# A change to a kernel

A Trainium2 kernel in Tile for eight cores. Each change is traced through the code before it is run; then its result is given, and at the end why.

## The inputs

From the reference program:

~~~python
D_MODEL = 1024
BATCH = 1
SEQ = 512
DEPTH = 2
D_MIX = D_MODEL
CONV_DIM = D_MIX // 2
CONV_GROUPS = 8
CONV_WIDTH = 31
GLA_HEADS = 4
GLA_VAL_DIM = D_MIX // 2
GLA_HEAD_V = GLA_VAL_DIM // GLA_HEADS
GLA_KEY_DIM = GLA_VAL_DIM // 2
GLA_HEAD_K = GLA_KEY_DIM // GLA_HEADS
GATE_RANK = 16
GATE_TAU = 16.0
GLA_CHUNK = 64
IN_COLS = 2 * CONV_DIM + 2 * GLA_KEY_DIM + 2 * GLA_VAL_DIM + GATE_RANK
MEM_LEN = 256
X_HEADS = 4
X_HEAD_DIM = D_MODEL // X_HEADS
D_FF = int(math.ceil(8 * D_MODEL / 3 / 256) * 256)
DEEPNORM_ALPHA = (2 * DEPTH) ** 0.25
DEEPNORM_BETA = (8 * DEPTH) ** -0.25
LN_EPS = 1e-5
kernel_name = "hybrid_conv_gla_deepnorm_trunk"
_drawn_inputs = setup_float32
def setup_float32(seed: int = 0) -> dict:
    key = jax.random.key(0)
    ks = jax.random.split(key, 24)
    nrm = lambda k, shape, scale: jax.random.normal(k, shape, jnp.float32) * scale
    gain = lambda k, shape: 1.0 + nrm(k, shape, 0.02)
    L = DEPTH
    return {
        "x": nrm(ks[0], (BATCH, SEQ, D_MODEL), 1.0),
        "mem": nrm(ks[1], (BATCH, MEM_LEN, D_MODEL), 1.0),
        "ln0_g": gain(ks[2], (D_MODEL,)),
        "ln0_b": nrm(ks[3], (D_MODEL,), 0.02),
        "w_in": nrm(ks[4], (L, D_MODEL, IN_COLS), D_MODEL ** -0.5),
        "w_a2": nrm(ks[5], (L, GATE_RANK, GLA_KEY_DIM), GATE_RANK ** -0.5),
        "b_a": nrm(ks[6], (L, GLA_KEY_DIM), 0.01),
        "conv_w": nrm(ks[7], (L, CONV_WIDTH, CONV_DIM), CONV_WIDTH ** -0.5),
        "conv_b": nrm(ks[8], (L, CONV_DIM), 0.02),
        "conv_ln_g": gain(ks[9], (L, CONV_DIM)),
        "conv_ln_b": nrm(ks[10], (L, CONV_DIM), 0.02),
        "gla_norm_g": gain(ks[11], (L, GLA_HEAD_V)),
        "w_mix_out": nrm(ks[12], (L, D_MIX, D_MODEL), DEEPNORM_BETA * D_MIX ** -0.5),
        "ln1_g": gain(ks[13], (L, D_MODEL)),
        "ln1_b": nrm(ks[14], (L, D_MODEL), 0.02),
        "w_xq": nrm(ks[15], (L, D_MODEL, D_MODEL), D_MODEL ** -0.5),
        "w_xkv": jnp.concatenate([
            nrm(ks[16], (L, D_MODEL, D_MODEL), D_MODEL ** -0.5),
            nrm(jax.random.fold_in(ks[16], 1), (L, D_MODEL, D_MODEL), DEEPNORM_BETA * D_MODEL ** -0.5)], axis=-1),
        "w_xo": nrm(ks[17], (L, D_MODEL, D_MODEL), DEEPNORM_BETA * D_MODEL ** -0.5),
        "ln2_g": gain(ks[18], (L, D_MODEL)),
        "ln2_b": nrm(ks[19], (L, D_MODEL), 0.02),
        "w_ffn_in": nrm(ks[20], (L, D_MODEL, 2 * D_FF), D_MODEL ** -0.5),
        "w_ffn_out": nrm(ks[21], (L, D_FF, D_MODEL), DEEPNORM_BETA * D_FF ** -0.5),
        "ln3_g": gain(ks[22], (L, D_MODEL)),
        "ln3_b": nrm(ks[23], (L, D_MODEL), 0.02),
    }
def setup_float32(seed=0):
    import zlib
    import numpy as np
    out = dict(_drawn_inputs(seed))
    spreads = {}
    factors = {'b_a': 8.0, 'conv_b': 6.678, 'conv_ln_g': 24.45, 'conv_ln_b': 24.628, 'gla_norm_g': 21.96}
    for name, (base, spread) in spreads.items():
        noise = np.random.default_rng([zlib.crc32(name.encode()), seed]).standard_normal(out[name].shape)
        drawn = base * np.exp(spread * noise) if base else spread * noise
        out[name] = __import__('jax').numpy.asarray(drawn.astype(out[name].dtype))
    for name, factor in factors.items():
        out[name] = (out[name] * factor).astype(out[name].dtype)
    return out
def setup_inputs():
    return {k: jnp.asarray(v).astype(jnp.bfloat16) for k, v in setup_float32(0).items()}
~~~

## The kernel

This version passes the check below. Parts that the changes do not touch are left out, as marked.

~~~python
from contextlib import ExitStack
import numpy as np
import concourse.bass as bass
import concourse.tile as tile
from concourse import mybir
BF = mybir.dt.bfloat16
F32 = mybir.dt.float32
AF = mybir.ActivationFunctionType
OP = mybir.AluOpType
AX = mybir.AxisListType
G8 = [list(range(8))]
D = 1024
T = 64
KT = 8
L = 2
ALPHA = float((2 * L) ** 0.25)
EPS = 1e-5
TAPS = 31
HALO = 30
FF = 2816
FS = FF // 8
DEPTH = 3
LNEXP = "natural_log_exp_and_others"
SILU = "silu_and_others"
# ... lines 25 to 31 left out
        "mem": (None, "hbm", None),
    }
def kernel(tc, ins, outs):
    nc = tc.nc
# ... lines 36 to 44 stand in the diff
        tc.add_manual_dep(inst.ins, dep.ins.name, mybir.DependencyInfo(cls, mybir.DependencyReason.DATA),
                          reason="order")
    with (
        tc.sbuf_pool(name="wts", bufs=1) as wp,
        tc.sbuf_pool(name="cst", bufs=1) as cp,
        tc.sbuf_pool(name="act", bufs=1) as ap,
        tc.sbuf_pool(name="tmp", bufs=1) as tp,
        tc.psum_pool(name="ps", bufs=8) as pp,
        ExitStack() as stack,
    ):
        stack.enter_context(tc.manual_schedule(engines={mybir.EngineType.PE, mybir.EngineType.Activation,
                                                        mybir.EngineType.DVE, mybir.EngineType.SP}))
        def ps(dtype=F32):
            n = 512 if dtype == F32 else 1024
            return pp.tile([128, n], dtype, tag="ps", name="ps")
        table, act = S.preload_act_table_set, S.activation
        table(LNEXP)
        ident = cp.tile([128, 128], BF, name="ident")
        V.memset(ident[:], 1.0)
        GP.affine_select(ident[:], ident[:], [[-1, 128]], OP.is_equal, 0.0, base=0, channel_multiplier=1)
        ones_d = cp.tile([128, 128], BF, name="ones_d")
        V.memset(ones_d[:], 1.0 / 1024)
        ident2 = cp.tile([128, 64], BF, name="ident2")
        V.memset(ident2[:], 1.0)
        for r in (slice(0, 64), slice(64, 128)):
            GP.affine_select(ident2[r], ident2[r], [[-1, 64]], OP.is_equal, 0.0, base=0, channel_multiplier=1)
        ones_c = cp.tile([128, 128], BF, name="ones_c")
        V.memset(ones_c[:], 1.0 / 512)
        ones_v = cp.tile([128, 128], BF, name="ones_v")
        V.memset(ones_v[:], 1.0 / 128)
        tri = cp.tile([128, 64], F32, name="tri")
        V.memset(tri[:], 1.0)
        for r in (slice(0, 64), slice(64, 128)):
            GP.affine_select(tri[r], tri[r], [[1, 64]], OP.is_ge, 0.0, base=0, channel_multiplier=-1)
# ... lines 79 to 87 stand in the diff
        V.memset(wsrc[:], 0.0)
        def warm(n):
            if n:
# ... lines 91 to 98 stand in the diff
            if gate_on is not None:
                after(i, gate_on, True)
            if len(chain) >= DEPTH:
                after(i, chain[-DEPTH], True)
# ... lines 103 to 106 left out
        rowsA = cp.tile([20, 128], BF, name="rowsA")
# ... lines 108 to 111 left out
            voff[nm] = r0
            r0 += n
        cwr = cp.tile([62, 512], BF, name="cwr")
        nc.scalar.dma_start(cwr[:], ins["conv_w"][:, :, :].rearrange("l w c -> (l w) c"))
# ... lines 116 to 122 stand in the diff
                          ("ln1_b", 16), ("ln2_g", 16), ("ln2_b", 16), ("ln3_g", 16), ("ln3_b", 16)):
                nc.sync.dma_start(rowsB[r0:r0 + n, :], ins[nm][:, :].flatten().rearrange("(a b) -> a b", b=128))
                voff[nm] = 20 + r0
                r0 += n
            nc.sync.dma_start(ltm[:], lt_table[bass.ds(pid, 1), :, :].rearrange("o p j -> (o p) j"))
        W = {}
        def tile_once(key, shape, tag):
            if key not in W:
                W[key] = wp.tile(shape, BF, tag=tag, name=tag)
            return W[key]
        def q_w_in(l):
            src = ins["w_in"][l].rearrange("(k p) c -> p k c", p=128)
            for a, b in ((512, 1024), (0, 512), (2048, 2576), (1024, 1536), (1536, 2048)):
                for k in (0, 4):
                    yield lambda a=a, b=b, k=k: (tile_once(("in", l), [128, KT, 2576], "w_in")[:, k:k + 4, a:b],
                                                 src[:, k:k + 4, a:b])
        def q_mx(l):
            src = ins["w_mix_out"][l].rearrange("(k p) c -> p k c", p=128)
            for k in range(0, KT, 2):
                yield lambda k=k: (tile_once(("mx", l), [128, KT, D], "mx")[:, k:k + 2, :], src[:, k:k + 2, :])
        def q_att(l):
            hd = (pid // 2) * 256
            src = ins["w_xkv"][l].rearrange("(k p) c -> p k c", p=128)
# ... lines 146 to 154 left out
        def q_ffn(l):
            src = ins["w_ffn_in"][l].rearrange("(k p) c -> p k c", p=128)
            for k in range(0, KT, 4):
                for gu in range(2):
                    yield lambda k=k, gu=gu: (tile_once(("fi", l), [128, 2, KT, FS], "wfi")[:, gu, k:k + 4, :],
# ... lines 160 to 164 left out
        def flush(n, gate_on=None):
            for _ in range(n):
                load(*queue.pop(0)(), gate_on)
                gate_on = None
        fr = wp.tile([128, KT * 2576], BF, tag="w_in", name="fr")
        w0 = fr[:, 0:3200].rearrange("p (k c) -> p k c", k=KT)
        snd0 = fr[:, 7296:8832].rearrange("p (s j t) -> p s j t", s=8, j=3)
        pjt = fr[:, 8832:10112].rearrange("p (j t) -> p j t", j=20)
# ... lines 173 to 178 left out
        memr = ap.tile([128, D], BF, tag="payB", name="memr")
        load(memr[:], ins["mem"][0])
        load_rows()
        prm = cp.tile([128, 142], F32, name="prm")
        prb = cp.tile([128, 142], BF, name="prb")
        cwt = cp.tile([128, 4, 62], BF, name="cwt")
        def pvec(nm, l, n, t=None):
            o = voff[nm] + l * n
            return (prm if t is None else t)[:, o:o + n]
        def ln_stats(y, y2, K, ones):
            st, st2 = ps(), ps()
            for k in range(K):
                P.matmul(st[:, 0:T], ones[:], y[:, k, :], start=(k == 0), stop=(k == K - 1))
            for k in range(K):
                P.matmul(st2[:, 0:T], ones[:], y2[:, k, :], start=(k == 0), stop=(k == K - 1))
# ... lines 194 to 205 stand in the diff
            return a.unsqueeze(2).broadcast_to([128, n, T])
        def layer_norm(y, y2, g, b, dst, fill):
            st, st2, m2 = ln_stats(y, y2, KT, ones_d)
# ... lines 209 to 217 stand in the diff
                V.tensor_tensor(z[:, a:a + 4], z[:, a:a + 4], tok(rs[:], 4), OP.mult)
                gate["ln"] = V.tensor_tensor(dst[:, a:a + 4], z[:, a:a + 4], feat(b[:, a:a + 4], 4), OP.add)
        def residual_sum(mm, h):
            y = tp.tile([128, KT, T], BF, tag="y", name="y")
            y2 = tp.tile([128, KT, T], BF, tag="lny2", name="y2")
            for i, o in enumerate(mm):
                s = slice(4 * i, 4 * i + 4)
                V.scalar_tensor_tensor(y[:, s].rearrange("p k t -> p (k t)"), h[:, s].rearrange("p k t -> p (k t)"),
                                       ALPHA, o, OP.mult, OP.add)
                S.activation(y2[:, s].rearrange("p k t -> p (k t)"), y[:, s].rearrange("p k t -> p (k t)"), AF.Square)
            return y, y2
        def residual_norm(mm, h, nm, l, dst, fill):
            y, y2 = residual_sum(mm, h)
            layer_norm(y[:], y2[:], pvec(nm + "_g", l, 8, prb), pvec(nm + "_b", l, 8, prb), dst[:], fill)
        def proj_T(w, x, kh=((0, 1, 2, 3), (4, 5, 6, 7))):
            o = [ps(), ps()]
            for hi, ks in enumerate(kh):
                for b in range(2):
                    for c in range(4):
                        for k in ks:
                            cc = b * 4 + c
                            P.matmul(o[b][:, c * T:(c + 1) * T], w[:, k, cc * 128:(cc + 1) * 128], x[:, k, :],
# ... lines 240 to 244 left out
        def mem_T():
            mt = ps(BF)
            for k in range(KT):
                P.transpose(mt[:, k * 128:(k + 1) * 128], memr[:, k * 128:(k + 1) * 128], ident[:])
            V.tensor_copy(memT[:], mt[:].rearrange("p (k m) -> p k m", k=KT))
        def make_ab(l):
            w, wo = W["kvq", l], W["wo", l]
            A = ap.tile([128, 8, 9 * 128], BF, tag="A", name="A")
            B = ap.tile([128, 8, D], BF, tag="B", name="B")
            AB[l] = A, B
            payA = ap.tile([128, 9, 128], BF, tag="payA", name="payA")
            payB = ap.tile([128, D], BF, tag="payB", name="payB")
            PAY[l] = payA[:].rearrange("p k m -> p (k m)"), payB[:]
# ... lines 258 to 263 stand in the diff
                    j = 2 * s_ + dt
                    for k in range(KT):
# ... lines 266 to 283 stand in the diff
                for k in range(KT):
                    P.matmul(pb[:, dt:dt + 1], w[:, 2, k, dt * 128:(dt + 1) * 128], bb[:, k:k + 1],
                             start=(k == 0), stop=(k == KT - 1))
            bq = tp.tile([128, 2], BF, tag="bq", name="bq")
            V.tensor_scalar(bq[:], pb[:, 0:2], 1.0 / 16, None, OP.mult)
            ao = [ps(), ps()]
            for kk in range(KT):
                for dt in range(2):
                    P.matmul(ao[kk // 4][:, (kk % 4) * 128:(kk % 4 + 1) * 128], wqT[:, dt, kk * 128:(kk + 1) * 128],
# ... lines 293 to 298 stand in the diff
            am = ps()
            for k in range(KT):
                P.matmul(am[:, 0:128], ones_d[:], ag[:, k, :], start=(k == 0), stop=(k == KT - 1))
            for dt in range(2):
                P.matmul(pb[0:1, 128:256], bq[:, dt:dt + 1], kvt[:, dt, :], start=(dt == 0), stop=(dt == 1))
# ... lines 304 to 315 stand in the diff
            with tc.collective(replica_groups=G8, shared_outs=[dst[:]], sems=1, stream="AB"[which]) as cc:
                (recv,) = cc.sems
                cc.remote_dma_broadcast_einops(dst[:], PAY[l][which], remote_sem=recv, repeat="R p f -> S p R f")
                after(cc.last_trigger, behind, False)
                cc.wait_inc(recv, 16, acquire=[dst[:]])
        def mixer(l, h):
            w = W.get(("in", l))
            c4 = lambda a: a.rearrange("p (c t) -> p c t", c=4)
            r3 = lambda a: a.rearrange("p (a t) -> p a t", a=2)
            flat = lambda a: a.rearrange("p a t -> p (a t)")
            par2 = (slice(0, 64), slice(64, 128))
            def cols(o, c0):
                for c in range(4):
                    for k in range(KT):
                        P.matmul(o[:, c * T:(c + 1) * T], w[:, k, c0 + c * 128:c0 + (c + 1) * 128], h[:, k, :],
                                 start=(k == 0), stop=(k == KT - 1))
            aT = tp.tile([16, T], BF, tag="aT", name="aT")
            vv = tp.tile([128, 256], BF, tag="vv", name="vv")
            sc = tp.tile([128, 256], F32, tag="sgc", name="sc")
            ue = tp.tile([128, 4, HALO + T], BF, tag="ue", name="ue")
            pay1 = tp.tile([128, 4, HALO], BF, tag="pay1", name="pay1")
            ga = ap.tile([128, 9, 4 * HALO], BF, tag="ga", name="ga")
            GP.memset(ga[:, 0, :], 0.0)
            b3 = ps()
            zp = ps()
            zs = tp.tile([128, 2, T], F32, tag="zs", name="zs")
            za = tp.tile([128, 2, T], F32, tag="za", name="za")
# ... lines 343 to 385 stand in the diff
                    P.matmul(b3[0:16, 0:T], w0[:, k, 384:400], h[:, k, :], start=(k == 0), stop=(k == KT - 1))
                z_gate()
                gate1()
                mem_T()
                gate2(lambda: None)
                diag_tiles(0)
                build_diag(0, (0, 1), GP)
                build_diag(0, (3,), V)
                yield None
# ... lines 395 to 404 stand in the diff
                    P.transpose(vp[par2[par], t * 128:(t + 1) * 128], pjt[:, 12 + hd, :], ident[:])
                v_src, r_src = vp[:, 0:256], flat(pjt[:, 16:20, :])
                q_src, k_src = pjt[:, 8:10, :], pjt[:, 10:12, :]
# ... lines 408 to 427 stand in the diff
            kd = tp.tile([128, 2, T], BF, tag="kd", name="kd")
# ... lines 429 to 440 stand in the diff
                    P.matmul(at[r, t * T:(t + 1) * T], ke[r, t, :], qe[r, t, :], start=True, stop=True)
            up = ps()
            for r in par2:
                for t in range(2):
                    P.matmul(up[r, t * 128:(t + 1) * 128], kt[r, t * 64:(t + 1) * 64], vv[r, t * 128:(t + 1) * 128],
                             start=True, stop=True)
            p2 = V.tensor_copy(pay2[:, 0:128].bitcast(BF), up[:, 0:256])
            gs = ap.tile([128, 8, 130], F32, tag="rcv", name="gs")
            with tc.collective(replica_groups=G8, shared_outs=[gs[:]], sems=1) as cc:
                (recv,) = cc.sems
# ... lines 451 to 499 stand in the diff
                for j in range(9):
                    for par, r in enumerate(par2):
                        sl = oos[par][:, t * T:(t + 1) * T]
# ... lines 503 to 543 stand in the diff
            mx = tp.tile([128, 2], F32, tag="mx", name="mx")
            pe = tp.tile([128, 2, 256], BF, tag="pe", name="pe")
            sm = tp.tile([128, 2], F32, tag="sm", name="sm")
            dr = tp.tile([128, 2, 128], BF, tag="dr", name="dr")
            pT = tp.tile([128, 2, 2, 128], BF, tag="pT", name="pT")
            sc = [ps(), ps()]
            halfs = (slice(0, 64), slice(64, 128))
            def scores(a):
                for k in range(KT):
                    for half in range(2):
                        r = 4 * half + 2 * a
                        P.matmul(sc[a][halfs[half], 0:256], y[:, k, :], A[:, r:r + 2, k * 128:(k + 1) * 128],
                                 start=(k == 0), stop=False)
# ... lines 557 to 567 stand in the diff
                for half in range(2):
                    r = 4 * half + 2 * a
                    P.matmul(sc[a][halfs[half], 0:256], sd[:], A[0:1, r:r + 2, 1024:1152], start=False, stop=True)
            lc = ps()
            for half in range(2):
                P.matmul(lc[halfs[half], 0:1], rs[0:1, :], one1[:], start=True, stop=True)
            warm(6)
            rc = tp.tile([128, 1], F32, tag="rc", name="rc")
            for a in range(2):
                V.tensor_reduce(mx[:, a:a + 1], sc[a][:, 0:256], AX.X, OP.max)
                if a == 0:
                    V.tensor_copy(rc[:], lc[:, 0:1])
# ... lines 580 to 587 stand in the diff
                             start=True, stop=True)
                S.activation(pT[:, a].rearrange("p i t -> p (i t)"), tq[:, 0:256], AF.Copy)
            h1 = ap.tile([128, KT, T], BF, tag="h1", name="h1")
            V.tensor_tensor(d[:], d[:], feat(pvec("ln1_g", l, 8), KT), OP.mult)
            V.tensor_tensor(d[:], d[:], tok(rs[:], KT), OP.mult)
            V.tensor_tensor(h1[:], d[:], feat(pvec("ln1_b", l, 8), KT), OP.add)
            xo = [ps(), ps()]
            for a in range(2):
                for b in range(2):
                    for c in range(4):
                        for half in range(2):
                            for i in range(2):
                                k = 4 * half + 2 * a + i
                                c0 = (4 * b + c) * 128
                                P.matmul(xo[b][:, c * T:(c + 1) * T], B[:, k, c0:c0 + 128],
                                         pT[:, a, i, halfs[half]], start=(a == 0 and c == 0 and half == 0 and i == 0),
                                         stop=(a == 1 and c == 3 and half == 1 and i == 1))
# ... lines 605 to 608 left out
        def ffn(l, h2, mid, stack2):
            hf = ap.tile([128, 2, 8, 256], BF, tag="hf", name="hf")
            with tc.collective(replica_groups=G8, shared_outs=[hf[:]], sems=2) as cc:
                for b in range(2):
                    cc.remote_dma_broadcast_einops(hf[:, b], h2[:, 4 * b:4 * b + 4].rearrange("p k t -> p (k t)"),
                                                   remote_sem=cc.sems[b], repeat="R p f -> S p R f")
                for b in range(2):
                    cc.wait_inc(cc.sems[b], 16, acquire=[hf[:, b]])
            rcv = ap.tile([128, 2, 8, 256], BF, tag="rcv", name="rcv")
            if l == 0:
                next(mid)
                next(mid)
            else:
                warm(14)
            table(SILU)
            souts = [rcv[:]] + ([AB[1][0][:]] if l == 0 else [])
            cc = stack2.enter_context(tc.collective(replica_groups=G8, shared_outs=souts, sems=1 + len(souts)))
            steps = iter(range(6))
# ... lines 627 to 635 stand in the diff
            wi, wo = W["fi", l], W["fo", l]
            hidb = tp.tile([128, 4, 512], BF, tag="big", name="hid")
            hid = hidb[:, 0:3]
            for i, (c0, n) in enumerate(HT):
                gp, upp = ps(), ps()
                for b, gu, o in ((0, 0, gp), (0, 1, upp), (1, 0, gp), (1, 1, upp)):
                    for k in range(4 * b, 4 * b + 4):
                        P.matmul(o[0:n, :], wi[:, gu, k, c0:c0 + n], hv[:, b, :, k % 4, :],
                                 start=(k == 0), stop=(k == KT - 1))
                    if (b, gu) != (0, 0):
                        step()
                sg = tp.tile([128, 512], BF, tag="sg", name="sg")
                act(sg[0:n, :], gp[0:n, :], AF.Silu)
# ... lines 649 to 655 stand in the diff
                for i, (c0, n) in enumerate(HT):
                    P.matmul(o[:], wo[0:n, i, c * 128:(c + 1) * 128], hid[0:n, i, :], start=(i == 0), stop=(i == 2))
                b = c // 4
                dst, src = snd[:, b, :, c % 4, :], o[:].rearrange("p (s t) -> p s t", s=8)
                if c % 2 == 0:
                    V.tensor_copy(dst, src)
                else:
                    ev = S.activation(dst, src, AF.Copy)
                if c % 4 == 3:
                    cc.remote_dma_broadcast_einops(rcv[:, b], snd[:, b].rearrange("p s c t -> p s (c t)"),
                                                   remote_sem=cc.sems[b], rearrange="R p S f -> S p R f")
            for b in range(2):
                cc.wait_inc(cc.sems[b], 16, acquire=[rcv[:, b]])
            if l == 0:
                cc.wait_inc(cc.sems[2], 16, acquire=[AB[1][0][:]])
            stack2.close()
            if l == 0:
                flush(6, ev)
# ... lines 674 to 684 left out
        dgs = {}
# ... lines 686 to 694 left out
        def build_diag(l, cs, eng, dep=None):
            for c in cs:
                step = 4 if eng is GP else 8
                for t0 in range(0, TAPS, step):
                    n = min(step, TAPS - t0)
                    dst = dgs[l, c][:, t0:t0 + n, :]
                    src = cwt[:, c, l * TAPS + t0:l * TAPS + t0 + n].unsqueeze(2).broadcast_to([128, n, 128])
                    if eng is GP:
                        i = GP.affine_select(dst, src, [[0, n], [-1, 128]], OP.is_equal, 0.0, base=0,
                                             channel_multiplier=1)
                    else:
                        i = V.tensor_tensor(dst, ident[:].unsqueeze(1).broadcast_to([128, n, 128]), src, OP.mult)
                    if dep is not None:
                        after(i, dep, True)
        pvA = ps(BF)
        P.transpose(pvA[:, 0:20], rowsA[:], ident[0:20, 0:20])
        V.tensor_copy(prm[:, 0:20], pvA[:, 0:20])
        S.activation(prb[:, 0:20], pvA[:, 0:20], AF.Copy)
        warm(4)
        zt = tp.tile([64, D], BF, tag="qw", name="zt")
        sq = tp.tile([128, D], F32, tag="big", name="sq")
        s1 = cp.tile([64, 4], F32, name="s1")
        mu, sq_, nm, rs0 = (s1[:, j:j + 1] for j in range(4))
        S.activation(sq[0:64, :], xr[:], AF.Square, accum_out=sq_)
# ... lines 719 to 731 stand in the diff
            for k in range(4):
                P.transpose(xt[b][:, k * T:(k + 1) * T], zt[:, (4 * b + k) * 128:(4 * b + k + 1) * 128], ident[0:64, 0:64])
        for b in range(2):
            sl = slice(4 * b, 4 * b + 4)
            V.tensor_tensor(h[:, sl], xt[b][:, 0:256].rearrange("p (k t) -> p k t", k=4),
                            feat(pvec("ln0_g", 0, 8)[:, sl], 4), OP.mult)
            h0 = V.tensor_tensor(h[:, sl], h[:, sl], feat(pvec("ln0_b", 0, 8, prb)[:, sl], 4), OP.add)
# ... lines 739 to 741 left out
        with tc.collective(replica_groups=G8, shared_outs=[hg[:]], sems=1) as cc:
            (recv,) = cc.sems
            cc.remote_dma_broadcast_einops(hg[:], h[:].rearrange("p k t -> p (k t)"), remote_sem=recv,
                                           repeat="R p f -> S p R f")
            cc.wait_inc(recv, 16, acquire=[hg[:]])
        mix0 = mixer(0, h)
        next(mix0)
        warm(6)
        hv0 = hg[:].rearrange("p r (k t) -> p r k t", k=KT)
        pj = [ps(), ps(), ps()]
        for j in range(3):
            for k in range(KT):
                P.matmul(pj[j][:], w0[:, k, j * 128:(j + 1) * 128], hv0[:, :, k, :], start=(k == 0), stop=(k == KT - 1))
            src = pj[j][:].rearrange("p (s t) -> p s t", s=8)
            if j == 0:
                S.activation(snd0[:, :, 0, :], src, AF.Copy)
# ... lines 758 to 772 stand in the diff
            V.tensor_copy(dst[:, :, 0:2, :], src[:, :, 0, 0:2, :])
            S.activation(dst[:, :, 3:5, :], src[:, :, 1, 0:2, :], AF.Copy)
            V.tensor_copy(dst[0:64, :, 2, :], src[0:64, :, 0, 2, :])
            V.tensor_copy(dst[64:128, :, 2, :], src[64:128, :, 1, 2, :])
            front["pj"] = pjt
        pvC = ps(BF)
        P.transpose(pvC[:, 0:122], rowsB[:], ident[0:122, 0:122])
        V.tensor_copy(prm[:, 20:142], pvC[:, 0:122])
        S.activation(prb[:, 20:142], pvC[:, 0:122], AF.Copy)
# ... lines 782 to 786 left out
        for l in range(L):
            y, y2 = finish(mix0 if l == 0 else mixer(l, h))
            if l == 0:
                flush(3)
# ... lines 791 to 798 left out
        fo = ap.tile([128, D], BF, tag="payB", name="fo")
        ff = ap.tile([64, 2, 8, 512], BF, tag="A", name="ff")
        with tc.collective(replica_groups=G8, shared_outs=[ff[:]], sems=2) as cc:
            for b in range(2):
# ... lines 803 to 809 left out
                cc.remote_dma_broadcast_einops(ff[:, b], fo[0:64, b * 512:(b + 1) * 512], remote_sem=cc.sems[b],
                                               repeat="R p f -> S p R f")
            for b in range(2):
                cc.wait_inc(cc.sems[b], 16, acquire=[ff[:, b]])
# ... lines 814 to 816 left out
~~~

## The check

Each version is built for the chip and then run in the instruction-level simulator with its race detector on. The run must end, and the outputs must be finite and agree with the reference within bounds. A version can fail by a data race, a semaphore race, a deadlock, NaN or inf, wrong values, a read of memory that it has not written, or a refusal by the build. The simulator fills memory that was never written with NaN and refuses most reads of bytes that still belong to an earlier tile. Tile gives a tile its slot at its first write; tiles of one tag take their slots in the order in which the code first writes them, while other ready work may be reordered; a deadlock over slots is found when the kernel is built. The race detector takes semaphore waits and drains, with what follows from them, as order. Queue order serves between TensorE's matmuls and transposes, except in the row-tile case below; on another engine it does not order a compute instruction's write after an earlier compute instruction's read, whatever the distance. It also counts as data races, when nothing orders them, two engines on one PSUM bank and 32-partition quadrant, reads included; two matmuls from different row tiles of one tiling mode into one bank and quadrant; and two Pool instructions in which different Q7 cores both read or both write the same 16 partitions, the cores being counted from each operand's start partition. A wait on an engine's compute instruction covers its earlier compute instructions. Most reads of SBUF or PSUM bytes last written under another tensor's name are refused, padding included.

## Change 1, to the kernel above

~~~diff
--- before.py
+++ after.py
@@ -36,9 +36,11 @@
     V, S, P, GP = nc.vector, nc.scalar, nc.tensor, nc.gpsimd
     out = outs[0]
     pid = nc.partition_id()
-    lt = np.zeros((8, 128, 8), np.float32)
+    lt = np.zeros((8, 128, 16), np.float32)
     for c in range(8):
-        lt[c, :, :c] = 1.0
+        for i in range(8):
+            lt[c, :, i] = 7 - i < c
+        lt[c, :, 8:15] = lt[c, :, 0:7]
     lt_table = nc.inline_tensor(lt, "lt_table")
     def after(inst, dep, sync):
         cls = mybir.DependencyClass.Sync if sync else mybir.DependencyClass.NoSync
@@ -79,9 +81,8 @@
         rst = cp.tile([128, 2, 64], F32, name="rst")
         V.memset(rst[:], 1.0)
         V.memset(rst[:, :, 0:1], 0.0)
-        rst8 = cp.tile([128, 2, 8], F32, name="rst8")
-        V.memset(rst8[:], 1.0)
-        V.memset(rst8[:, :, 0:1], 0.0)
+        zero8 = cp.tile([128, 8], F32, name="zero8")
+        V.memset(zero8[:], 0.0)
         one1 = cp.tile([1, 1], F32, name="one1")
         V.memset(one1[:], 1.0)
         wsrc = cp.tile([128, 512], BF, name="wsrc")
@@ -91,8 +92,6 @@
                 o = ps()
                 for i in range(n):
                     P.matmul(o[:], ones_d[:], wsrc[:], start=(i == 0), stop=(i == n - 1))
-        epsb = cp.tile([128, 1], F32, name="epsb")
-        V.memset(epsb[:], EPS)
         chain = []
         def load(dst, src, gate_on=None):
             i = nc.sync.dma_start(dst, src)
@@ -116,7 +115,7 @@
         wa2 = cp.tile([16, 2, 256], BF, name="wa2")
         nc.scalar.dma_start(wa2[:], ins["w_a2"][:, :, :].rearrange("l r d -> r l d"))
         rowsB = cp.tile([122, 128], BF, name="rowsB")
-        ltm = cp.tile([128, 8], F32, name="ltm")
+        ltm = cp.tile([128, 16], F32, name="ltm")
         def load_rows():
             r0 = 0
             for nm, n in (("conv_b", 8), ("conv_ln_g", 8), ("conv_ln_b", 8), ("gla_norm_g", 2), ("ln1_g", 16),
@@ -194,12 +193,12 @@
             m2 = tp.tile([128, T], F32, tag="m2", name="m2")
             S.activation(m2[:], st[:, 0:T], AF.Square)
             return st, st2, m2
+        def rsqrt(dst, var, power=-0.5):
+            GP.tensor_scalar(dst, var, EPS, power, OP.add, OP.pow)
         def ln_var(st2, m2):
             var = tp.tile([128, T], F32, tag="var", name="var")
             V.tensor_tensor(var[:], st2[:, 0:T], m2[:], OP.subtract)
-            lv = tp.tile([128, T], F32, tag="lv", name="lv")
-            act(lv[:], var[:], AF.Ln, bias=epsb[:])
-            return lv
+            return var
         def tok(a, n):
             return a.unsqueeze(1).broadcast_to([128, n, T])
         def feat(a, n):
@@ -209,9 +208,9 @@
             warm(fill)
             d = tp.tile([128, KT, T], BF, tag="lnd", name="d")
             V.tensor_tensor(d[:], y, tok(st[:, 0:T], KT), OP.subtract)
-            lv = ln_var(st2, m2)
+            var = ln_var(st2, m2)
             rs = tp.tile([128, T], BF, tag="rsb", name="rs")
-            act(rs[:], lv[:], AF.Exp, scale=-0.5)
+            rsqrt(rs[:], var[:])
             z = tp.tile([128, KT, T], BF, tag="lnz", name="z")
             V.tensor_tensor(z[:], d[:], feat(g, KT), OP.mult)
             for a in (0, 4):
@@ -258,6 +257,17 @@
             kvt = tp.tile([128, 4, 128], BF, tag="kvt", name="kvt")
             wqT = tp.tile([128, 2, D], BF, tag="big", name="wqT")
             ag = tp.tile([128, KT, 128], BF, tag="qw", name="ag")
+            tq = [ps(BF), ps(BF)]
+            for dt in range(2):
+                for k in range(KT):
+                    P.transpose(tq[dt][:, k * 128:(k + 1) * 128], w[:, 2, k, dt * 128:(dt + 1) * 128], ident[:])
+            V.tensor_copy(wqT[:, 0], tq[0][:])
+            S.activation(wqT[:, 1], tq[1][:], AF.Copy)
+            bb = tp.tile([128, KT], BF, tag="bb", name="bb")
+            V.tensor_copy(bb[:], pvec("ln1_b", l, 8))
+            g16 = tp.tile([128, KT], F32, tag="g16", name="g16")
+            V.tensor_scalar(g16[:], pvec("ln1_g", l, 8), 1.0 / 16, None, OP.mult)
+            yield
             o = ps()
             for s_ in range(2):
                 for dt in range(2):
@@ -266,18 +276,7 @@
                         P.matmul(o[:, j * 128:(j + 1) * 128], w[:, s_, k, dt * 128:(dt + 1) * 128], memT[:, k, :],
                                  start=(k == 0), stop=(k == KT - 1))
             yield
-            S.activation(kvt[:].rearrange("p j m -> p (j m)"), o[:], AF.Copy)
-            tq = [ps(BF), ps(BF)]
-            for dt in range(2):
-                for k in range(KT):
-                    P.transpose(tq[dt][:, k * 128:(k + 1) * 128], w[:, 2, k, dt * 128:(dt + 1) * 128], ident[:])
-            V.tensor_copy(wqT[:, 0], tq[0][:])
-            yield
-            S.activation(wqT[:, 1], tq[1][:], AF.Copy)
-            bb = tp.tile([128, KT], BF, tag="bb", name="bb")
-            V.tensor_copy(bb[:], pvec("ln1_b", l, 8))
-            g16 = tp.tile([128, KT], F32, tag="g16", name="g16")
-            V.tensor_scalar(g16[:], pvec("ln1_g", l, 8), 1.0 / 16, None, OP.mult)
+            V.tensor_copy(kvt[:].rearrange("p j m -> p (j m)"), o[:])
             yield
             pb = ps()
             for dt in range(2):
@@ -293,6 +292,12 @@
                              kvt[:, dt, :], start=(dt == 0), stop=(dt == 1))
             yield
             for b in range(2):
+                bo = ps()
+                for dt in range(2):
+                    P.matmul(bo[:], kvt[:, 2 + dt, :], wo[:, dt, b * 512:(b + 1) * 512], start=(dt == 0), stop=(dt == 1))
+                S.activation(payB[:, b * 512:(b + 1) * 512], bo[:], AF.Copy)
+            yield
+            for b in range(2):
                 V.tensor_tensor(ag[:, 4 * b:4 * b + 4], ao[b][:].rearrange("p (k m) -> p k m", k=4),
                                 g16[:, 4 * b:4 * b + 4].unsqueeze(2).broadcast_to([128, 4, 128]), OP.mult)
             yield
@@ -304,12 +309,6 @@
             GP.memset(payA[:, 8, :], 0.0)
             V.tensor_tensor(payA[:, 0:8], ag[:], am[:, 0:128].unsqueeze(1).broadcast_to([128, KT, 128]), OP.subtract)
             S.activation(payA[0:1, 8, :], pb[0:1, 128:256], AF.Copy)
-            yield
-            for b in range(2):
-                bo = ps()
-                for dt in range(2):
-                    P.matmul(bo[:], kvt[:, 2 + dt, :], wo[:, dt, b * 512:(b + 1) * 512], start=(dt == 0), stop=(dt == 1))
-                S.activation(payB[:, b * 512:(b + 1) * 512], bo[:], AF.Copy)
             yield
         def send_ab(l, which, behind):
             dst = AB[l][which]
@@ -343,43 +342,45 @@
             gg = tp.tile([128, 2, T], F32, tag="gg", name="gg")
             bc = tp.tile([128, 2, T], F32, tag="bc", name="bc")
             pay2 = tp.tile([128, 130], F32, tag="pay2", name="pay2")
-            bl = pay2[:, 128:130]
+            bl = tp.tile([128, 2], F32, tag="bl", name="bl")
             ee = tp.tile([128, 3, 2, T], F32, tag="ee", name="ee")
             def z_gate():
                 V.tensor_copy(aT[:], b3[0:16, 0:T])
                 for t in range(2):
                     P.matmul(zp[:, t * T:(t + 1) * T], wa2[:, l, t * 128:(t + 1) * 128], aT[:], start=True, stop=True)
             def conv_in(cg, ca, between):
-                V.tensor_scalar(sc[:], cg, -40.0, None, OP.max)
-                act(sc[:], sc[:], AF.Exp, scale=-1.0)
-                act(sc[:], sc[:], AF.Ln, bias=1.0)
-                act(sc[:], sc[:], AF.Exp, scale=-1.0)
+                act(sc[:], cg, AF.Tanh, scale=0.5)
                 between()
-                p1 = V.tensor_tensor(pay1[:], c4(sc[:])[:, :, T - HALO:], c4(ca)[:, :, T - HALO:], OP.mult)
+                V.scalar_tensor_tensor(pay1[:], c4(sc[:])[:, :, T - HALO:], 1.0, c4(ca)[:, :, T - HALO:], OP.add, OP.mult)
                 with tc.collective(replica_groups=G8, shared_outs=[ga[:, 1:9, :]], sems=1) as cc:
                     (recv,) = cc.sems
                     cc.remote_dma_broadcast_einops(ga[:, 1:9, :], flat(pay1[:]), remote_sem=recv,
                                                    repeat="R p f -> S p R f")
+                    ga_sent = cc.last_trigger
                     cc.wait_inc(recv, 16, acquire=[ga[:, 1:9, :]])
-                V.tensor_tensor(ue[:, :, HALO:], c4(sc[:]), c4(ca), OP.mult)
+                V.scalar_tensor_tensor(ue[:, :, HALO:], c4(sc[:]), 1.0, c4(ca), OP.add, OP.mult)
                 if l == 0:
-                    flush(2, p1)
+                    flush(1, ga_sent)
             def gate1():
                 V.tensor_tensor(zs[:], r3(zp[:, 0:128]), feat(pvec("b_a", l, 2), 2), OP.add)
-                S.activation(za[:], zs[:], AF.Abs)
-                act(za[:], za[:], AF.Exp, scale=-1.0)
+                V.tensor_scalar(za[:], zs[:], 0.0, -1.0, OP.abs_max, OP.mult)
+                if l > 0:
+                    table(LNEXP)
+                act(za[:], za[:], AF.Exp)
                 act(za[:], za[:], AF.Ln, bias=1.0)
             def halo():
                 V.tensor_copy(ue[:, :, 0:HALO], ga[:, bass.ds(pid, 1), :].rearrange("p o (c t) -> p (o c) t", c=4))
             def gate2(vcopy):
                 V.scalar_tensor_tensor(gg[:], zs[:], 0.0, za[:], OP.min, OP.subtract)
                 V.tensor_tensor_scan(flat(bc[:]), flat(rst[:]), flat(gg[:]), 0.0, OP.mult, OP.add)
-                V.tensor_scalar(bl, bc[:, :, T - 1], 1.0 / 16, None, OP.mult)
+                V.tensor_scalar(bl[:], bc[:, :, T - 1], 1.0 / 16, None, OP.mult)
                 for t in range(2):
                     act(ee[:, 2, t, :], bc[:, t, :], AF.Exp, scale=-1.0 / 16, bias=bl[:, t:t + 1])
                 vcopy()
                 act(ee[:, 0], bc[:], AF.Exp, scale=1.0 / 16)
                 act(ee[:, 1], bc[:], AF.Exp, scale=-1.0 / 16)
+                act(pay2[:, 128:130], bl[:], AF.Exp)
+                table(SILU)
             if l == 0:
                 warm(4)
                 for k in range(KT):
@@ -395,10 +396,9 @@
                 ab = make_ab(0)
                 next(ab)
                 next(ab)
-                next(ab)
                 gather_front()
                 next(ab)
-                conv_in(flat(pjt[:, 4:8, :]), flat(pjt[:, 0:4, :]), lambda: next(ab))
+                conv_in(flat(pjt[:, 4:8, :]), flat(pjt[:, 0:4, :]), lambda: None)
                 vp = ps(BF)
                 for hd in range(4):
                     t, par = divmod(hd, 2)
@@ -408,20 +408,21 @@
                 S.activation(vv[:], v_src, AF.Copy)
             else:
                 bcg, bca, br, bqk, bv = ps(), ps(), ps(), ps(), ps()
+                cols(bcg, 512)
                 for k in range(KT):
                     P.matmul(b3[0:16, 0:T], w[:, k, 2560:2576], h[:, k, :], start=(k == 0), stop=(k == KT - 1))
-                cols(bcg, 512)
-                z_gate()
                 cols(bca, 0)
-                conv_in(bcg[:, 0:256], bca[:, 0:256], lambda: cols(bqk, 1024))
+                def between():
+                    z_gate()
+                    gate1()
+                conv_in(bcg[:, 0:256], bca[:, 0:256], between)
+                cols(bqk, 1024)
                 for k in range(KT):
                     wv = w[:, k, 1536:2048].rearrange("p (a q e) -> p q a e", a=2, q=2)
                     for par in range(2):
                         P.matmul(bv[par2[par], 0:256], h[:, k, :], wv[:, par], start=(k == 0), stop=(k == KT - 1))
-                cols(br, 2048)
                 v_src, r_src = bv[:, 0:256], br[:, 0:256]
                 q_src, k_src = r3(bqk[:, 0:128]), r3(bqk[:, 128:256])
-                gate1()
                 gate2(lambda: S.activation(vv[:], v_src, AF.Copy))
             qe = tp.tile([128, 2, T], BF, tag="qe", name="qe")
             ke = tp.tile([128, 2, T], BF, tag="ke", name="ke")
@@ -429,12 +430,25 @@
             V.tensor_tensor(kd[:], ee[:, 2], k_src, OP.mult)
             V.scalar_tensor_tensor(qe[:], ee[:, 0], 0.125, q_src, OP.mult, OP.mult)
             V.tensor_tensor(ke[:], ee[:, 1], k_src, OP.mult)
+            cv = ps()
+            def conv(a, e):
+                for i in range(a, e):
+                    c, j = divmod(i, TAPS)
+                    P.matmul(cv[:, c * T:(c + 1) * T], dgs[l, c][:, j, :], ue[:, c, j:j + T],
+                             start=(j == 0), stop=(j == TAPS - 1))
+            if l == 0:
+                next(ab)
+            else:
+                halo()
+                conv(0, 31)
             kp = ps(BF)
             for r in par2:
                 for t in range(2):
                     P.transpose(kp[r, t * 64:(t + 1) * 64], kd[r, t, :], ident[r, r])
             kt = tp.tile([128, 128], BF, tag="kt", name="kt")
             V.tensor_copy(kt[:], kp[:, 0:128])
+            if l > 0:
+                conv(31, 47)
             at = ps()
             for r in par2:
                 for t in range(2):
@@ -451,49 +465,48 @@
                 cc.remote_dma_broadcast_einops(gs[:], pay2[:], remote_sem=recv, repeat="R p f -> S p R f")
                 sent = cc.last_trigger
                 cc.wait_inc(recv, 16, acquire=[gs[:]])
-            halo()
+            if l == 0:
+                halo()
             am = tp.tile([128, 2, T], BF, tag="am", name="am")
             V.tensor_tensor(am[:], r3(at[:, 0:128]), tri[:].unsqueeze(1).broadcast_to([128, 2, T]), OP.mult)
-            if l == 0:
-                flush(2, p2)
+            rg = tp.tile([128, 256], BF, tag="rg", name="rg")
+            if l == 0:
+                act(rg[:], r_src, AF.Silu)
+                flush(1, sent)
                 for _ in ab:
                     pass
                 send_ab(0, 0, sent)
                 send_ab(0, 1, sent)
+                conv(0, 124)
             else:
                 send_ab(1, 1, sent)
-                flush(6, p2)
-            sr = tp.tile([128, 256], F32, tag="sgr", name="sr")
-            V.tensor_scalar(sr[:], r_src, -40.0, None, OP.max)
-            act(sr[:], sr[:], AF.Exp, scale=-1.0)
-            act(sr[:], sr[:], AF.Ln, bias=1.0)
-            act(sr[:], sr[:], AF.Exp, scale=-1.0)
-            rg = tp.tile([128, 256], BF, tag="rg", name="rg")
-            V.tensor_tensor(rg[:], sr[:], r_src, OP.mult)
-            cv = ps()
-            for c in range(4):
-                for j in range(TAPS):
-                    P.matmul(cv[:, c * T:(c + 1) * T], dgs[l, c][:, j, :], ue[:, c, j:j + T],
-                             start=(j == 0), stop=(j == TAPS - 1))
+                flush(6, sent)
+                conv(47, 124)
             bm = tp.tile([128, 2, 8], F32, tag="bm", name="bm")
-            lt2 = ltm[:].unsqueeze(1).broadcast_to([128, 2, 8])
+            lt2 = ltm[:, 8:15].unsqueeze(1).broadcast_to([128, 2, 7])
+            dd = tp.tile([128, 2, 8], F32, tag="dd", name="dd")
             pr = tp.tile([128, 2, 8], F32, tag="pr", name="pr")
             cy = tp.tile([128, 4, T], BF, tag="cy", name="cy")
             cy2 = tp.tile([128, 4, T], BF, tag="cy2", name="cy2")
-            V.tensor_tensor(bm[:], gs[:, :, 128:130].rearrange("p j a -> p a j"), lt2, OP.mult)
-            V.tensor_tensor_scan(flat(pr[:]), flat(rst8[:]), flat(bm[:]), 0.0, OP.mult, OP.add)
-            V.tensor_tensor(bm[:], pr[:, :, 7:8].broadcast_to([128, 2, 8]), pr[:], OP.subtract)
-            act(bm[:], bm[:], AF.Exp)
+            V.memset(dd[:, :, 0:1], 0.0)
+            V.scalar_tensor_tensor(dd[:, :, 1:8], gs[:, 7:0:-1, 128:130].rearrange("p j a -> p a j"), -1.0,
+                                   lt2, OP.add, OP.mult)
+            V.tensor_scalar(dd[:], dd[:], 1.0, None, OP.add)
+            for a in range(2):
+                V.tensor_tensor_scan(pr[:, a, :], dd[:, a, :], zero8[:], 1.0, OP.mult, OP.add)
+            V.tensor_tensor(bm[:], pr[:], ltm[:, 0:8].unsqueeze(1).broadcast_to([128, 2, 8]), OP.mult)
             gy = V.tensor_tensor(cy[:], c4(cv[:, 0:256]), feat(pvec("conv_b", l, 4), 4), OP.add)
             if l == 0:
                 flush(6, gy)
             S.activation(cy2[:], cy[:], AF.Square)
-            V.tensor_tensor(bm[:], bm[:], lt2, OP.mult)
             qw = tp.tile([128, 2, 8, T], BF, tag="qw", name="qw")
             def make_qw(t):
                 V.tensor_tensor(qw[:, t], tok(qe[:, t, :], 8), feat(bm[:, t, :], 8), OP.mult)
             make_qw(0)
             st, st2, m2 = ln_stats(cy, cy2, 4, ones_c)
+            if l > 0:
+                cols(br, 2048)
+                act(rg[:], r_src, AF.Silu)
             gsb = gs[:, :, 0:128].bitcast(BF)
             oos = [ps(), ps()]
             def inter(t):
@@ -503,41 +516,35 @@
                         if j == 0:
                             P.matmul(sl, vv[r, t * 128:(t + 1) * 128], am[r, t, :], start=True, stop=False)
                         else:
-                            P.matmul(sl, gsb[r, j - 1, t * 128:(t + 1) * 128], qw[r, t, j - 1, :],
+                            P.matmul(sl, gsb[r, 8 - j, t * 128:(t + 1) * 128], qw[r, t, j - 1, :],
                                      start=False, stop=(j == 8))
             inter(0)
             cn = tp.tile([128, 4, T], F32, tag="cn", name="cn")
             V.tensor_tensor(cn[:], cy[:], tok(st[:, 0:T], 4), OP.subtract)
-            lv = ln_var(st2, m2)
+            var = ln_var(st2, m2)
             rs = tp.tile([128, T], F32, tag="rs", name="rs")
-            act(rs[:], lv[:], AF.Exp, scale=-0.5)
+            rsqrt(rs[:], var[:])
             make_qw(1)
-            warm(2)
             inter(1)
             V.tensor_tensor(cn[:], cn[:], feat(pvec("conv_ln_g", l, 4), 4), OP.mult)
             V.tensor_tensor(cn[:], cn[:], tok(rs[:], 4), OP.mult)
             V.tensor_tensor(cn[:], cn[:], feat(pvec("conv_ln_b", l, 4), 4), OP.add)
-            sn = tp.tile([128, 256], F32, tag="sgc", name="sn")
-            V.tensor_scalar(sn[:], flat(cn[:]), -40.0, None, OP.max)
-            osb = tp.tile([128, 4, T], BF, tag="osb", name="osb")
+            mixT = tp.tile([128, 8, T], BF, tag="mixT", name="mixT")
             o2 = tp.tile([128, 4, T], BF, tag="o2", name="o2")
             for par in range(2):
                 S.activation(o2[:, par::2, :], r3(oos[par][:, 0:128]), AF.Square)
-                V.tensor_copy(osb[:, par::2, :], r3(oos[par][:, 0:128]))
+            act(mixT[:, 0:4, :], cn[:], AF.Silu)
+            table(LNEXP)
+            og = tp.tile([128, 4, T], F32, tag="og", name="og")
+            for par in range(2):
+                V.scalar_tensor_tensor(og[:, par::2, :], r3(oos[par][:, 0:128]), pvec("gla_norm_g", l, 1),
+                                       c4(rg[:])[:, par::2, :], OP.mult, OP.mult)
             ms = ps()
             P.matmul(ms[:, 0:256], ones_v[:], flat(o2[:]), start=True, stop=True)
             warm(4)
-            act(sn[:], sn[:], AF.Exp, scale=-1.0)
             lvr = tp.tile([128, 256], F32, tag="lvr", name="lvr")
-            act(lvr[:], ms[:, 0:256], AF.Ln, bias=epsb[:])
-            act(sn[:], sn[:], AF.Ln, bias=1.0)
-            act(lvr[:], lvr[:], AF.Exp, scale=-0.5)
-            act(sn[:], sn[:], AF.Exp, scale=-1.0)
-            og = tp.tile([128, 256], F32, tag="og", name="og")
-            V.scalar_tensor_tensor(og[:], flat(osb[:]), pvec("gla_norm_g", l, 1), rg[:], OP.mult, OP.mult)
-            mixT = tp.tile([128, 8, T], BF, tag="mixT", name="mixT")
-            V.tensor_tensor(flat(mixT[:, 4:8, :]), og[:], lvr[:], OP.mult)
-            V.tensor_tensor(mixT[:, 0:4, :], c4(sn[:]), cn[:], OP.mult)
+            rsqrt(lvr[:], ms[:, 0:256])
+            V.tensor_tensor(mixT[:, 4:8, :], og[:], c4(lvr[:]), OP.mult)
             mm = proj_T(W["mx", l], mixT, ((4, 5, 6, 7), (0, 1, 2, 3)))
             yield residual_sum(mm, h)
         def attention(l, y, y2, A, B):
@@ -557,11 +564,11 @@
             scores(0)
             st, st2, m2 = ln_stats(y, y2, KT, ones_d)
             scores(1)
-            lv = ln_var(st2, m2)
+            var = ln_var(st2, m2)
             sd = tp.tile([1, T], BF, tag="sd", name="sd")
-            act(sd[:], lv[0:1, :], AF.Exp, scale=0.5)
+            rsqrt(sd[:], var[0:1, :], 0.5)
             rs = tp.tile([128, T], F32, tag="rs", name="rs")
-            act(rs[:], lv[:], AF.Exp, scale=-0.5)
+            rsqrt(rs[:], var[:])
             d = tp.tile([128, KT, T], F32, tag="lnd", name="d")
             V.tensor_tensor(d[:], y[:], tok(st[:, 0:T], KT), OP.subtract)
             for a in range(2):
@@ -580,8 +587,7 @@
                 V.tensor_scalar(mx[:, a:a + 1], mx[:, a:a + 1], rc[:], -1.0, OP.mult, OP.mult)
                 act(pe[:, a, :], sc[a][:, 0:256], AF.Exp, scale=rc[:], bias=mx[:, a:a + 1], accum_out=sm[:, a:a + 1])
             for a in range(2):
-                V.reciprocal(sm[:, a:a + 1], sm[:, a:a + 1])
-                V.tensor_scalar(dr[:, a, :], ident[:], sm[:, a:a + 1], None, OP.mult)
+                V.tensor_scalar(dr[:, a, :], ident[:], sm[:, a:a + 1], None, OP.divide)
                 tq = ps()
                 for i in range(2):
                     P.matmul(tq[:, i * 128:(i + 1) * 128], pe[:, a, i * 128:(i + 1) * 128], dr[:, a, :],
@@ -627,9 +633,9 @@
             def step():
                 if l == 0:
                     i = next(steps, 9)
-                    if i < 4:
+                    if i < 5:
                         next(mid)
-                    if i == 4:
+                    if i == 5:
                         cc.remote_dma_broadcast_einops(AB[1][0][:], PAY[1][0], remote_sem=cc.sems[2],
                                                        repeat="R p f -> S p R f")
             hv = hf[:].rearrange("p b r (k t) -> p b r k t", k=4)
@@ -649,7 +655,6 @@
                 hm = V.tensor_tensor(hid[0:n, i, :], sg[0:n, :], upp[0:n, :], OP.mult)
                 if i == 0:
                     gate["hid"] = hm
-            table(LNEXP)
             snd = ap.tile([128, 2, 8, 4, T], BF, tag="hf", name="snd")
             for c in range(8):
                 o = ps()
@@ -719,13 +724,12 @@
         V.tensor_scalar(zt[:], xr[:], 1.0 / 1024, 0.0, OP.mult, OP.add, accum_out=mu)
         V.tensor_tensor(nm, mu, mu, OP.mult)
         V.scalar_tensor_tensor(sq_, sq_, 1.0 / 1024, nm, OP.mult, OP.subtract)
-        act(sq_, sq_, AF.Ln, bias=epsb[0:64])
-        act(rs0, sq_, AF.Exp, scale=-0.5)
+        rsqrt(rs0, sq_)
         V.tensor_scalar(zt[:], xr[:], mu, rs0, OP.subtract, OP.mult)
         pvB = ps(BF)
         for c in range(4):
             P.transpose(pvB[:, 62 * c:62 * (c + 1)], cwr[:, c * 128:(c + 1) * 128], ident[0:62, 0:62])
-        S.activation(cwt[:].rearrange("p c w -> p (c w)"), pvB[:, 0:248], AF.Copy)
+        S.activation(cwt[:].rearrange("p c w -> p (c w)"), pvB[:, 0:248], AF.Copy, scale=0.5)
         h = ap.tile([128, KT, T], BF, tag="h", name="h")
         xt = [ps(BF), ps(BF)]
         for b in range(2):
@@ -758,15 +762,16 @@
             elif j == 1:
                 V.tensor_copy(snd0[:, :, 1, :], src)
             else:
-                S.activation(snd0[:, 0:4, 2, :], src[:, 0:4], AF.Copy)
-                ev0 = V.tensor_copy(snd0[:, 4:8, 2, :], src[:, 4:8])
+                ev0 = S.activation(snd0[:, :, 2, :], src, AF.Copy)
         rx0 = ap.tile([128, 8, 3 * T], BF, tag="rcv", name="rx0")
         with tc.collective(replica_groups=G8, shared_outs=[rx0[:]], sems=1) as cc:
             (recv,) = cc.sems
             cc.remote_dma_broadcast_einops(rx0[:], snd0.rearrange("p s j t -> p s (j t)"), remote_sem=recv,
                                            rearrange="R p S f -> S p R f")
+            rx_sent = cc.last_trigger
             cc.wait_inc(recv, 16, acquire=[rx0[:]])
         build_diag(0, (2,), GP, ev0)
+        flush(2, rx_sent)
         def gather_front():
             dst = pjt.rearrange("p (q j) t -> p q j t", j=5)
             src = rx0[:].rearrange("p (q e) (j t) -> p q e j t", e=2, j=3)
~~~

### Trace

1. Hunks in order.
- lt: `[8,128,8]` becomes `[8,128,16]`, reversed, with a copy at 8:15.
- cst: `rst8` becomes `zero8` and `epsb` is dropped. `ltm` is now `[128,16]`.
- `rsqrt` is new, on `GP`. `ln_var` returns `var` and loses `lv`.
- `layer_norm` takes its `rs` from `rsqrt`.
- `make_ab`: the `tq` transposes move to the front, the kvt copy moves to `V`, and the payB block moves ahead of `ag`.
- mixer: `bl` becomes a tile of its own, sigmoid becomes Tanh, and gate1, gate2 and the table loads change.
- l=0 and l=1: the counts of `next(ab)`, the order of `cols`, and the `conv` split between other PE work.
- The chunk weights are now a product scan over `gs[:, 7:0:-1, ...]`. `inter` indexes `8 - j`.
- The tail uses Silu; `osb` is gone; `og` reads PSUM; `rsqrt(lvr[:], ms[:, 0:256])`.
- attention: `rsqrt` for `sd` and `rs`, and a divide for `dr`.
- ffn: step counts 5, and `table(LNEXP)` is removed.
- front: `rsqrt(rs0, sq_)`, `cwt` scaled by 0.5, `ev0` moved to `S`, and a flush behind `rx_sent`.

2. Chunk weights. Does the reversed product equal the old exponential of differences? `lt[c,:,i] = 7 - i < c`, so slot i stands for chunk 7-i. `pay2[:, 128:130]` now holds E = exp(bl). `dd[...,0]` is 0 and becomes 1 after `V.tensor_scalar(dd[:], dd[:], 1.0, None, OP.add)`. `dd[...,1+i]` is (E[7-i]-1)*lt[i]+1, so it is E[7-i] where that chunk precedes c and 1 elsewhere. The scan starts from 1.0 with multiply by dd and add zero8.
- c=3, slot 7 (chunk 0): the product over chunks 1 to 7 that are below 3 is E1*E2, as wanted.
- Slot 5 (chunk 2): only the ones for chunks 3 to 7, so 1.
- Slot 0 (chunk 7): masked by `ltm[:, 0:8]` to 0.

In `inter`, j=1 uses `gsb[r, 7]` with `qw[..., 0]`, and j=8 uses `gsb[r, 0]` with `qw[..., 7]`; they match. The slice 7:0:-1 gives 7 entries against `lt2` of 7. Column 15 of `ltm` is never read. The arithmetic holds.

3. Sigmoid. `act(sc[:], cg, AF.Tanh, scale=0.5)` followed by (sc+1)*ca is 2*sigmoid(cg)*ca. The factor 2 goes into `ue` and into the halo through `pay1`. `cwt` carries `scale=0.5`, and both `dgs` builders read `cwt`. `conv_b` is added after `cv` and is not scaled, as required. The value is unchanged.

4. gate1: `abs_max` with 0.0 then times -1 is -|zs|. `act(za, Exp)` and Ln with bias 1 give log(1+exp(-|z|)). gate2 takes min(zs,0)-za. Unchanged.

5. Tables. At l=0, `gate2` ends with `table(SILU)`, after which `conv_in` runs Tanh and `rg` runs Silu. After the second Silu, `table(LNEXP)` is loaded, and the attention Exp follows it. The ffn loads SILU and now leaves it. At l=1 Tanh runs first, then `between` calls `gate1`, which loads LNEXP for l>0 before Exp and Ln. Whether the SILU set holds Tanh, the Trainium skill does not say; it remains a small risk.

6. `make_ab` yields. New order: (1) tq, bb and g16; (2) o; (3) kvt; (4) pb, bq and ao; (5) payB; (6) ag; (7) am and payA. In the ffn at l=0 there are two `next(mid)`, then `step` with i=0..4 gives five more, seven in all. At i=5 payA is sent, and `steps` has six values against nine calls. payA is complete before the trigger. At l=0 the mixer takes 2 + 1 + 1 and drains the rest with `for _ in ab` before both `send_ab` calls. Both payloads are written first.

7. `bl` as a separate tile: `V` writes it, `act(ee[:, 2...], bias=bl[:, t:t+1])` reads it, and `act(pay2[:, 128:130], bl[:], AF.Exp)` fills the payload columns; columns 0:128 come from `up`. All 130 columns are written before the broadcast.

8. PSUM slots at l=1. First writes run bcg, b3, bca, zp, bqk, bv, cv, kp: eight. `at` then needs a bank back; bcg is read by Tanh, b3 by the `aT` copy and zp by `gate1`, all written earlier in the program. `br` is now first written after st and st2, and is freed by Silu. Then oos takes two and ms one. By then cv has been read by `gy`. No cycle shows in the printed lines.

9. Is `GP.tensor_scalar(dst, var, EPS, power, OP.add, OP.pow)` legal at each call? `GP` is `nc.gpsimd`, from `V, S, P, GP = nc.vector, nc.scalar, nc.tensor, nc.gpsimd`.
- `layer_norm`: `var` comes from `tp.tile`, SBUF; `rs` is SBUF.
- convolution norm: `rsqrt(rs[:], var[:])`, the same.
- attention: `var[0:1, :]` into `sd`, and `var` into `rs`, all SBUF.
- front: `rs0` and `sq_` are columns of `s1`, a `cp` tile, SBUF.
- GLA norm: `ms = ps()`, then `P.matmul(ms[:, 0:256], ones_v[:], flat(o2[:]), start=True, stop=True)`, then `rsqrt(lvr[:], ms[:, 0:256])`.

`ps()` returns `pp.tile(...)` and `pp` is `tc.psum_pool`. So the source of the last one is PSUM, and the engine reading it is GpSimd. The old line there was `act(lvr[:], ms[:, 0:256], AF.Ln, bias=epsb[:])`, on ScalarE, which has a PSUM port.

10. Does anything copy `ms` to SBUF first? Between the matmul and the call stand only `warm(4)` and the `lvr` tile. The helper passes `var` straight through. The Trainium skill, on PSUM, states that GpSimd cannot touch PSUM at all and that such an operand fails the back end's verifier. The engine is named outright, not `nc.any`, so no routing can move it. The line is traced in both layers, on every schedule: an illegal operand, met at build time.

11. Remaining places. `og` as `scalar_tensor_tensor` has one PSUM tensor (`oos`), a `[128,1]` fp32 scalar and an SBUF `rg`; one PSUM input is legal on VectorE. `V.tensor_scalar(dr, ident, sm, None, OP.divide)` is 1/sm on the diagonal, with sm in SBUF. `flush(1, sent)` and `flush(2, rx_sent)` only move load gates. The queue tail is not printed in full, but the l=0 totals stay equal: 2+2 before, 1+1+2 now.

12. Weighing. The weight algebra, the sigmoid scaling and the generator counts all hold. The one certain fault is `rsqrt(lvr[:], ms[:, 0:256])`, a Pool instruction with a PSUM source. It does not depend on timing and precedes any run; the unknown Tanh membership of the SILU set ranks far below. The forecast is that the build refuses the kernel at that operand.

Verdict before the run: the build refuses it (chance of passing: 3 in 100).

### Result

The version was refused by the build.

~~~text
AssertionError: tensor_scalar on nc.gpsimd: op0=add and op1=pow must each be one of bypass, add, subtract, mult, max, min, is_equal, is_gt, is_ge, is_le, is_lt, the Pool engine's TENSOR_SCALAR op set (neuron-cc: NCC_IXCG966 "Instruction engine check failed (Pool)"; a bit-vector op pair is a Vector-engine-only form there, NCC_IBIR766). not_equal and the bit-vector ops run on nc.vector.tensor_scalar; divide, pow, mod and abs_max on neither engine's tensor_scalar
~~~

## Trying a fix

The message rejects the operator pair, before any operand's memory matters: `GP.tensor_scalar(dst, var, EPS, power, OP.add, OP.pow)` has op1=pow, outside the Pool set. The first norm traced, `rsqrt(rs0, sq_)` or an earlier unprinted one, already meets it. The message refuses `pow` on `nc.vector` too, so a change of engine alone is no cure. It also names `abs_max` and `divide`, which `gate1` and `dr` give to `V.tensor_scalar`. The trace's PSUM operand, `ms`, is a second fault in the same helper. A repair can supply a power of var + EPS on an engine that reads PSUM: Ln with bias, then Exp scaled by the power, on ScalarE. Changing the helper mends every caller; the table set must then suit each call. `min(z, -z)` replaces the absolute value, and reciprocal with mult the divide.

~~~diff
--- before.py
+++ after.py
@@ -93,4 +93,6 @@
                 for i in range(n):
                     P.matmul(o[:], ones_d[:], wsrc[:], start=(i == 0), stop=(i == n - 1))
+        epsb = cp.tile([128, 1], F32, name="epsb")
+        V.memset(epsb[:], EPS)
         chain = []
         def load(dst, src, gate_on=None):
@@ -195,5 +197,8 @@
             return st, st2, m2
         def rsqrt(dst, var, power=-0.5):
-            GP.tensor_scalar(dst, var, EPS, power, OP.add, OP.pow)
+            p, n = var.shape
+            lv = tp.tile([128, 256], F32, tag="lv", name="lv")
+            act(lv[0:p, 0:n], var, AF.Ln, bias=epsb[0:p])
+            act(dst, lv[0:p, 0:n], AF.Exp, scale=power)
         def ln_var(st2, m2):
             var = tp.tile([128, T], F32, tag="var", name="var")
@@ -350,4 +355,6 @@
                     P.matmul(zp[:, t * T:(t + 1) * T], wa2[:, l, t * 128:(t + 1) * 128], aT[:], start=True, stop=True)
             def conv_in(cg, ca, between):
+                if l > 0:
+                    table(SILU)
                 act(sc[:], cg, AF.Tanh, scale=0.5)
                 between()
@@ -364,5 +371,5 @@
             def gate1():
                 V.tensor_tensor(zs[:], r3(zp[:, 0:128]), feat(pvec("b_a", l, 2), 2), OP.add)
-                V.tensor_scalar(za[:], zs[:], 0.0, -1.0, OP.abs_max, OP.mult)
+                V.scalar_tensor_tensor(za[:], zs[:], -1.0, zs[:], OP.mult, OP.min)
                 if l > 0:
                     table(LNEXP)
@@ -520,4 +527,5 @@
                                      start=False, stop=(j == 8))
             inter(0)
+            table(LNEXP)
             cn = tp.tile([128, 4, T], F32, tag="cn", name="cn")
             V.tensor_tensor(cn[:], cy[:], tok(st[:, 0:T], 4), OP.subtract)
@@ -525,4 +533,5 @@
             rs = tp.tile([128, T], F32, tag="rs", name="rs")
             rsqrt(rs[:], var[:])
+            table(SILU)
             make_qw(1)
             inter(1)
@@ -588,5 +597,6 @@
                 act(pe[:, a, :], sc[a][:, 0:256], AF.Exp, scale=rc[:], bias=mx[:, a:a + 1], accum_out=sm[:, a:a + 1])
             for a in range(2):
-                V.tensor_scalar(dr[:, a, :], ident[:], sm[:, a:a + 1], None, OP.divide)
+                V.reciprocal(sm[:, a:a + 1], sm[:, a:a + 1])
+                V.tensor_scalar(dr[:, a, :], ident[:], sm[:, a:a + 1], None, OP.mult)
                 tq = ps()
                 for i in range(2):
@@ -656,4 +666,5 @@
                 if i == 0:
                     gate["hid"] = hm
+            table(LNEXP)
             snd = ap.tile([128, 2, 8, 4, T], BF, tag="hf", name="snd")
             for c in range(8):
~~~

No `pow`, `abs_max` or `divide` remains in the printed lines, and ScalarE may read `ms` from PSUM. The `lv` tile takes 1 KiB per partition, while the change dropped the tags `sgr` and `osb`, 1.5 KiB together. LNEXP is loaded before each Ln and SILU before each Tanh and Silu. What may have been hidden is Tanh outside the SILU set, a deadlock over the reordered PSUM tiles, or a race in the new load gates; these leave the odds a little above even. Chance of passing: 60 in 100.

The patched version passed the check.

The run confirms that no refused operation is left and that the reordered banks, the load gates and Tanh under the SILU set pass the check; the patched version was not run on a chip. The patch cures the fault. It gives up the norms on Pool, restores the ffn's `table(LNEXP)`, adds three table calls and computes attention's Ln twice. No hunk was tested alone. The "earlier unprinted one" is a guess at left-out lines.

## Why change 1 failed

The deciding rule comes from the message: `tensor_scalar` on GpSimd and on VectorE takes a fixed set of operations, whatever memory its operands lie in. Before the change these lines kept to it. The roots were taken with Ln and Exp on ScalarE, the absolute value with `AF.Abs`, and the softmax sum was inverted by `V.reciprocal` and applied with `OP.mult`.

On a chip. The build refuses this version, so no program exists and nothing reaches a chip.

The trace in hindsight. The outcome was reached by a wrong cause: steps 9 and 10 blamed the PSUM source of `rsqrt(lvr[:], ms[:, 0:256])`. No step tested `pow`, although step 9 asked whether the call is "legal at each call".

Step 12, "The one certain fault": false. All six printed `rsqrt` calls carry the refused pair, and by the message `abs_max` and `divide` are not accepted either (not run alone). Step 4 checked the arithmetic of the first, and step 11 the arithmetic and operand memory of the second, but neither checked the operations. Its forecast that the build refuses the kernel "at that operand" is false too: the message names the operations, and `rsqrt(rs0, sq_)` comes earlier in the build.

The PSUM source is a separate fault by the Trainium skill's PSUM page (not run alone). The patched version lacks it, since ScalarE now reads `ms`.

Step 6 rests on left-out lines for `mid`. The patched version keeps Tanh under the SILU set and passes the check, but that does not settle step 5's doubt, whether the set holds Tanh.

To carry over. When a change moves arithmetic into a `tensor_scalar` on GpSimd or VectorE, check each ALU operation against what that engine's `tensor_scalar` accepts, as well as the memory of every operand. By the message, neither engine's accepts `pow`, `divide` or `abs_max`.
